# A change to a kernel

A Trainium2 kernel in raw Bass. Each change is traced through the code before it is run; then its result is given, and at the end why.

## The inputs

From the reference program:

~~~python
D_MODEL = 1024
BATCH = 1
SEQ = 512
DEPTH = 2
DEC_BATCH = 8
DEC_SEQ = 8
PAST_LEN = 1024
PAGE_SIZE = 128
HEAD_DIM = 64
GLA_HEADS = D_MODEL // 256
GLA_DV = 64
GLA_DK = 32
GLA_RANK = 16
GLA_TAU = 16.0
HGRN_HEADS = D_MODEL // 256
HGRN_DK = 64
HGRN_DV = 64
ATT_HEADS = D_MODEL // 128
DILATED_GROUPS = ((128, 1), (512, 4), (2048, 16))
WINDOW_MAX = 2048
ROT_DIM = HEAD_DIM // 4
ROPE_THETA = 500000.0
CHUNK = 64
D_FF = 2816
N_EXPERTS = 8
TOP_K = 2
D_FF_EXPERT = 1408
EPS = 1e-6
MIX_WIDTH = GLA_HEADS * GLA_DV + HGRN_HEADS * HGRN_DV + ATT_HEADS * HEAD_DIM
IN_SPLITS = (
    GLA_HEADS * GLA_DK,
    GLA_HEADS * GLA_DK,
    GLA_HEADS * GLA_DV,
    GLA_RANK,
    GLA_HEADS * GLA_DV,
    HGRN_HEADS * HGRN_DK,
    HGRN_HEADS * HGRN_DK,
    HGRN_HEADS * HGRN_DV,
    HGRN_HEADS * HGRN_DV,
    ATT_HEADS * HEAD_DIM,
    ATT_HEADS * HEAD_DIM,
    ATT_HEADS * HEAD_DIM,
)
N_IN = sum(IN_SPLITS)
N_DENSE = (DEPTH + 1) // 2
N_MOE = DEPTH // 2
~~~

The reference program's inputs, by name, type and shape:

~~~text
x_prompt: float32 [1, 512, 1024]
x_sample: float32 [8, 8, 1024]
state_gla: float32 [2, 8, 4, 32, 64]
state_hgrn: float32 [2, 8, 4, 64, 64]
cache_k_win: float32 [2, 8, 1024, 8, 64]
cache_v_win: float32 [2, 8, 1024, 8, 64]
norm_mix_g: float32 [2, 1024]
w_in: float32 [2, 1024, 3344]
gla_w_gate_up: float32 [2, 16, 128]
gla_b_gate: float32 [2, 128]
gla_norm_g: float32 [2, 64]
hgrn_lb_logits: float32 [2, 256]
hgrn_norm_g: float32 [2, 64]
attn_q_norm_g: float32 [2, 64]
attn_k_norm_g: float32 [2, 64]
w_out: float32 [2, 1024, 1024]
norm_ffn_g: float32 [2, 1024]
ffn_w_gate: float32 [1, 1024, 2816]
ffn_w_up: float32 [1, 1024, 2816]
ffn_w_down: float32 [1, 2816, 1024]
moe_w_router: float32 [1, 1024, 8]
moe_w_gate: float32 [1, 8, 1024, 1408]
moe_w_up: float32 [1, 8, 1024, 1408]
moe_w_down: float32 [1, 8, 1408, 1024]
~~~

## The kernel

This version passes the check below. Parts that the changes do not touch are left out, as marked.

~~~python
from contextlib import ExitStack
import numpy as np
import concourse.bass as bass
from concourse import mybir
F32 = mybir.dt.float32
F32R = mybir.dt.float32r
U32 = mybir.dt.uint32
ALU = mybir.AluOpType
ACT = mybir.ActivationFunctionType
AX = mybir.AxisListType
P = 128
D_MODEL, SEQ, DEPTH, NB, DEC, PAST = 1024, 512, 2, 8, 8, 1024
NS = NB * DEC
T = SEQ + NS
HALF = T // 2
KC = D_MODEL // P
TT = SEQ // P
EPS = 1e-6
HEADS_A = HEADS_B = 4
DK_A, DK_B, DV, DH = 32, 64, 64, 64
# ... lines 21 to 23 left out
FE = 11
EXPERTS = (2, 8)
# ... lines 26 to 28 left out
R = 6
SLOT = FE * P
# ... lines 31 to 48 left out
NFEAT = sum(HAS_W)
NV = 8
U_IN = NV + NFEAT
U_OUT = KC
U_EXP = 2 * FE + KC
RING0 = [0, U_IN + U_OUT + EXPERTS[0] * U_EXP]
NVU = NV - 2
UD0 = [0, NVU + U_OUT + EXPERTS[0] * U_EXP]
UD_ITEMS = UD0[1] + NVU + U_OUT
# ... lines 58 to 64 left out
N_ROW = 1 + SUB
ITEM_AT = {x: n for n, x in enumerate(ITEMS)}
CAP = 160
N_EXP = 8
# ... lines 69 to 86 stand in the diff
          ("mask8", NS), ("ident", P), ("bones", P),
          ("rot", P), ("reset", T), ("maskb", NB), ("riota", 8), ("before", P), ("slots", MAX_ITEMS), ("tokens", TT + 1), ("heads4", 4), ("heads2", 2),
          ("to_row", P + BLK - 1), ("of_row16", P), ("of_row8", NS)]
COFF, _o = {}, 0
# ... lines 91 to 160 left out
    return np.ascontiguousarray(np.concatenate([c[n].astype(np.float32) for n, _ in CONSTS], 1))
def build(nc, d):
    ctx = ExitStack()
    with ctx:
        def sb(name, cols):
            return ctx.enter_context(nc.sbuf_tensor(name, [P, cols], F32))
        def sem(name):
            return ctx.enter_context(nc.semaphore(name))
        def tiles(ap, n):
            return ap.rearrange("p (n t) -> p n t", n=n)
        X = tiles(sb("residual", KC * T), KC)
        ring = tiles(sb("weight_ring", R * SLOT), R)
        C = sb("constants", NCONST)
        const = {n: C[:, o:o + w] for n, (o, w) in COFF.items()}
# ... lines 175 to 178 left out
        item_tab = ctx.enter_context(nc.sbuf_tensor("item_table", [1, MAX_ITEMS + 2], mybir.dt.int32))
        N_LIN, N_SCR = 13 * T, 12736
        N_PROJ = 7 * T
        with ExitStack() as over:
            over.enter_context(nc.sbuf_tensor("below_proj_1", [P, (TT + 1) * D_MODEL + N_LIN], F32))
            Ph = tiles(over.enter_context(nc.sbuf_tensor("proj_in_hi", [P, KC * T], F32R)), KC)
            over.enter_context(nc.sbuf_tensor("below_proj_2", [P, 8 * T + N_PROJ], F32))
            Pl = tiles(over.enter_context(nc.sbuf_tensor("proj_in_lo", [P, KC * T], F32R)), KC)
            Uh, Ul = (tiles(over.enter_context(nc.sbuf_tensor(n, [P, 2 * 1024], F32R)), 2) for n in ("proj_weights_hi", "proj_weights_lo"))
        with ExitStack() as over:
            Hh, Hl = (tiles(over.enter_context(nc.sbuf_tensor(n, [P, KC * T], F32R)), KC) for n in ("ffn_in_hi", "ffn_in_lo"))
# ... lines 190 to 195 stand in the diff
        G = tiles(LIN[:, 9 * T:13 * T], 4)
        H = tiles(sb("normed_or_mixed", KC * T), KC)
        mix = H
        qk_ = sb("attn_qk", 8 * T)
        QK = tiles(qk_, 8)
        SCR = sb("scratch", N_SCR)
# ... lines 202 to 204 left out
        def carve(base, *sizes):
            out, o = [], 0
            for s in sizes:
                out.append(base[:, o:o + s])
                o += s
            return out
# ... lines 211 to 241 left out
        S = H[:, 4:8, :].rearrange("p a t -> p (a t)")[:, 0:CT * 4 * DV].rearrange("p (c k v) -> p c k v", c=CT, k=4)
# ... lines 243 to 255 left out
        N_STEP = TT * (AH // 2)
        PTs = tiles(pt_, 2)
        Os = LIN[:, 7168:7168 + P]
        Qs = LIN[:, 6144:7168].rearrange("p (b h q) -> p b h q", b=NB, h=4)
# ... lines 260 to 278 stand in the diff
        xd = nc.dram_tensor("normed_rows", (T + CAP, D_MODEL), F32, kind="Internal").ap()
        tab = nc.dram_tensor("slot_table", ((MAX_ITEMS + 1) * CAP, 2), U32, kind="Internal").ap()
        ps = ctx.enter_context(nc.psum_tensor("ps", [P, 8, 512], F32))
        def pair(k):
# ... lines 283 to 285 left out
        router_in = sem("router_in")
        x_in, c_in, rest_in, w_land = [sem(f"x_in{i}") for i in range(4)], sem("vectors_in"), sem("consts_in"), [sem(f"weights_in{i}") for i in range(R)]
        s0_in = [sem("gla_state_in"), sem("hgrn_state_in")]
        piece_in = [sem(f"cache_piece_in{i}") for i in range(NPC)]
        stored_s, shifted = sem("states_out"), sem("caches_shifted")
        stored_kv = sem("new_kv_out")
        lb_exp, lb_ready, eps_ready, kt_zero = (sem(n) for n in ("lb_exp", "lb_ready", "eps_ready", "kt_zeroed"))
        sq_ready, sq_used, rinv_ready, h_ready = (sem(n) for n in ("sq_ready", "sq_used", "rinv_ready", "h_ready"))
        h_odd = sem("odd_h_lo_ready")
        v_ready, v_half = sem("v_ready"), sem("v_product")
        unit_done, pe_job, act_job, dve_job = (sem(n) for n in ("unit_done", "pe_job", "act_job", "dve_job"))
        out_evac = sem("out_evac")
        dch, ach = sem("dve_chain"), sem("act_chain")
        lf_abs, lf_ready = sem("lf_abs"), sem("logf_ready")
# ... lines 300 to 306 left out
        upd_done, s_ready, vbd_ready, vbd_used, supd_done, sn_ready = (sem(n) for n in (
            "upd_done", "s_ready", "vbd_ready", "vbd_used", "supd_done", "sn_ready"))
        o_done, osq_ready, oss_done, orinv_ready, mixl_ready = (sem(n) for n in (
            "o_done", "osq_ready", "oss_done", "orinv_ready", "mixl_ready"))
        sc_done, sc_free, mx_ready, p_ready, pn_ready, pt_ps, pt_ready, pv_done, mixc_ready = (sem(n) for n in (
            "sc_done", "sc_free", "mx_ready", "p_ready", "pn_ready", "pt_ps", "pt_ready", "pv_done", "mixc_ready"))
        qs_ready, spv_half, os_ready, os_turned = (sem(n) for n in ("qs_ready", "spv_half", "sample_out_ready", "sample_out_turned"))
        ssc_done, ssc_free, smx_ready, sp_ready, spt_ps, spt_ready, spv_done, smix_ready = (sem(n) for n in (
            "ssc_done", "ssc_free", "smx_ready", "sp_ready", "spt_ps", "spt_ready", "spv_done", "smix_ready"))
        sig_ready = sem("sig_ready")
        pf_ready, phi_ready, uhi_ready, u_split = (sem(n) for n in (
            "proj_float_ready", "proj_hi_ready", "proj_weights_hi_ready", "proj_weights_split"))
        hf_ready, hhi_ready, whi_ready, w_split, prod_ready, hidhi_ready, hidlo_ready = (sem(n) for n in (
            "h_float_ready", "h_hi_ready", "weights_hi_ready", "weights_split", "hidden_float", "hidden_hi", "hidden_lo"))
        xtok_ps, xtok_ready, htok_ps, htok_ready, rexp, rexp_done, chosen, ranked, coded, items_ready = (
            sem(n) for n in ("xtok_ps", "xtok_ready", "htok_ps", "htok_ready", "gate_diff", "gate_exp", "chosen", "ranked",
                             "coded", "items_ready"))
        lt_done, lt_ready, rl_done = sem("logits_by_expert"), sem("logits_by_expert_copied"), sem("logits_done")
        spare_in, xd_in, tab_in = sem("spare_rows_in"), sem("normed_rows_out"), sem("slot_table_filled")
# ... lines 326 to 334 stand in the diff
        def pf_ffn(L):
            return PF0[L] + U_OUT
        released = []
        for L in range(DEPTH):
            for half in range(2):
# ... lines 340 to 346 stand in the diff
            n = piece_order.index((b, part))
            return L * len(piece_order) + n, n % NPC
        last_piece, piece_count = {}, {}
        uses, user = [0] * NPC, [None] * NPC
        for L in range(DEPTH):
            for b, part in piece_order:
                m, slot = cache_piece(L, b, part)
# ... lines 354 to 357 left out
        def piece_landed(eng, L, b, part):
            m, slot = cache_piece(L, b, part)
            eng.wait_ge(piece_in[slot], 16 * piece_count[m])
            return pieces[slot]
        Y_FIRST = 16 * (TT + 1 + 1)
# ... lines 363 to 366 left out
        def _(sp):
# ... lines 368 to 386 left out
            for L in range(DEPTH):
# ... lines 388 to 405 left out
                for u in range(U_OUT):
# ... lines 407 to 410 left out
                    if u == R - 1:
# ... lines 412 to 417 left out
                        for at, (b, part) in enumerate(piece_order):
# ... lines 419 to 422 left out
                            m, slot = cache_piece(L, b, part)
                            if at >= NPC:
                                _, bb, pp = last_piece[m]
                                sp.wait_ge((ssc_done, ssc_done, spv_half, spv_done)[pp], L * NB + bb + 1)
                            if part < 2:
                                sp.dma_start(tiles(pieces[slot], 2), d["kcache"][L, b][:, 2 * part:2 * part + 2]).then_inc(piece_in[slot], 16)
                            else:
                                k = 4 * (part - 2)
                                sp.dma_start(tiles(pieces[slot], 4), d["vcache"][L, b][:, k:k + 4]).then_inc(piece_in[slot], 16)
# ... lines 432 to 434 left out
                with sp.Fori(0, EXPERTS[L]) as e:
                    for j in range(U_EXP):
                        s = (base_ring + j) % R
                        sp.wait_ge(unit_done, e * U_EXP + (base_ud + j - R + 1))
                        if j < 2 * FE:
                            src = d["w_gu"][bass.ds(e * (2 * FE) + j, 1)].rearrange("o p c -> (o p) c")
                            sp.dma_start(ring[:, s, 0:1024], src).then_inc(w_land[s], 16)
                            if j % 2 == 0 and j < 20:
                                shift(e * 5 + (3 + j // 4), (j // 2) % 2)
                        else:
                            src = d["w_dn"][bass.ds(e * KC + (j - 2 * FE), 1)].rearrange("o p c -> (o p) c")
# ... lines 446 to 451 stand in the diff
                sp.dma_start(d["y"][tt * P:tt * P + rows], X_tok[0:rows, tt, :]).then_inc(y_first, 16)
            for tt in range(TT + 1):
# ... lines 454 to 473 stand in the diff
        def _(pool):
            pool.wait_ge(rest_in, 16)
            for L in range(DEPTH):
                for c in range(KC):
                    pool.wait_ge(phi_ready, L * KC + c + 1)
                    nc.gpsimd.tensor_tensor(Pl[:, c, :], sq[:, c % 4, :], Ph[:, c, :], ALU.subtract).then_inc(h_ready, 1)
                for u in range(2):
                    pool.wait_ge(*released[RING0[L] + U_IN + u - R])
# ... lines 482 to 572 left out
            def load_slots(rows):
                for st, w in PART:
                    pool.dma_start(got[st][0:w], rows(st * P, w)).then_inc(rows_in, 16)
            def fetch():
                for st, w in PART:
                    nc.gpsimd.indirect_dma_start(XT[st][0:w], None, xd, by_rows(got[st][0:w, 0:1])).then_inc(x_land, 16)
            def add_rows(done):
                for st, w in PART:
                    nc.gpsimd.indirect_dma_start(d["y"], by_rows(put[st][0:w, 0:1]), YT[st][0:w], None,
                                                 compute_op=ALU.add).then_inc(done, 16)
# ... lines 583 to 590 left out
            load_slots(lambda o, w: tab[o:o + w])
            pool.wait_ge(rows_in, 32)
            pool.wait_ge(xd_in, 16 * (TT + 1))
            fetch()
# ... lines 595 to 623 stand in the diff
        @block.scalar
        def _(act):
            chain = [0]
            def link(op):
# ... lines 628 to 630 left out
            def norm(k, buf, out, wait_x, between=lambda c: None):
                for c in range(KC):
# ... lines 633 to 636 left out
                    nc.scalar.activation(buf[:, c % 4, :], X[:, c, :], ACT.Square).then_inc(sq_ready, 1)
                act.wait_ge(sq_used, KC * k + KC)
                link(nc.scalar.activation(split(out), pair(0), ACT.Ln, bias=eps_col, scale=1.0 / D_MODEL))
                nc.scalar.activation(out, out, ACT.Exp, scale=-0.5).then_inc(rinv_ready, 1)
# ... lines 641 to 644 left out
            for L in range(DEPTH):
# ... lines 646 to 663 left out
                for n in range(10):
# ... lines 665 to 668 left out
                    half, tt = n // 5, n % 5
# ... lines 670 to 674 left out
                for n, (kind, i) in enumerate(JOBS):
# ... lines 676 to 686 left out
                    src = pair((n + 1) % 4)
# ... lines 688 to 816 left out
                if L == 0:
# ... lines 818 to 821 left out
                    for e in range(EXPERTS[0]):
# ... lines 823 to 825 left out
                        for j in range(U_EXP):
# ... lines 827 to 829 left out
                            if j < 2 * FE and j % 2 == 0:
                                act.wait_ge(unit_done, e * U_EXP + (ud_ffn(0) + j + 1))
                                if i >= 2:
                                    act.wait_ge(prod_ready, e * FE + (i - 1))
                                nc.scalar.activation(split(ft[:, i % 2, :]), pair(j % 4), ACT.Silu).then_inc(sig_ready, 1)
                            elif j < 2 * FE:
                                act.wait_ge(prod_ready, e * FE + (i + 1))
                                nc.scalar.activation(hidh[:, i, :], ft[:, 2 + i % 2, :], ACT.Copy).then_inc(hidhi_ready, 1)
            for tt in range(TT + 1):
                rows = P if tt < TT else NS
                act.wait_ge(xtok_ps, tt + 1)
                k = 2 + 2 * (tt % 3)
                nc.scalar.activation(X_tok[0:rows, tt, :].rearrange("p (a c) -> p a c", a=2), ps[0:rows, k:k + 2, :],
                                     ACT.Copy).then_inc(xtok_ready, 1)
            act.wait_ge(stored_kv, 2 * 16 * (2 + 2 * NB))
            for tt in range(TT + 1):
                rows = P if tt < TT else NS
                act.wait_ge(htok_ps, tt + 1)
                k = 2 * (tt % 2)
                nc.scalar.activation(H_tok[0:rows, tt, :].rearrange("p (a c) -> p a c", a=2), ps[0:rows, 4 + k:6 + k, :],
# ... lines 850 to 890 stand in the diff
                for a in range(2):
                    op = nc.tensor.matmul(out_pair[:, a, :], w, rhs[:, a * HALF:a * HALF + HALF], start=k == 0, stop=k == kn - 1)
                return op
            def gemm3(out, w, r, k, kn):
# ... lines 895 to 897 left out
            def landed(n):
                pe.wait_ge(w_land[n % R], 16 * (n // R + 1))
                return ring[:, n % R, :]
            def split_unit(n, kn):
                L = n >= RING0[1]
                u = n - RING0[L]
                pe.wait_ge(u_split, L * U_IN + u + 1)
# ... lines 905 to 913 left out
            for L in range(DEPTH):
# ... lines 915 to 973 left out
                        nc.tensor.transpose(ps[:, 1, c * P:c * P + P], kd[:, c * P:c * P + P], const["ident"])
# ... lines 975 to 977 left out
                    nc.tensor.transpose(ps[0:NS, KDS_BANK[ct], o:o + P], kd[:, SEQ:T], const["ident"]).then_inc(kdt_ps, 1)
# ... lines 979 to 1136 left out
                                op = nc.tensor.transpose(ps[:, 4 + h, kb * P:kb * P + P], Pp[i][:, h, kb * P:kb * P + P], const["ident"])
# ... lines 1138 to 1148 left out
                            nc.tensor.transpose(ps[:, 3 + c // 4, (c % 4) * P:(c % 4) * P + P], Ps[:, q, c:PAST:8], const["ident"])
                        nc.tensor.transpose(ps[0:NS, 5, 0:P], Ps[:, q, PAST:PAST + NS], const["ident"]).then_inc(spt_ps, 1)
                    if b >= 2:
                        pe.wait_ge(os_ready, NB * L + b - 1)
                        nc.tensor.transpose(ps[:, 6 + b % 2, 0:P], Os, const["ident"]).then_inc(os_turned, 1)
# ... lines 1154 to 1200 left out
                def ffn_products(j, k, kn, w):
                    src = (Hh, Hl) if j < 2 * FE else (hidh, hidl)
# ... lines 1203 to 1264 left out
                op = nc.tensor.transpose(ps[0:rows, 2, tt * 8:tt * 8 + 8], LT[:, tt * P:tt * P + rows], const["ident"][0:8, 0:8])
# ... lines 1266 to 1270 left out
            nc.tensor.matmul(ps[:, 0, 0:40], const["before"], M, start=True, stop=True, skip_group_check=True)
            for t2 in range(TT + 1):
                n = TT + 1 - t2
                op = nc.tensor.matmul(ps[:, 0, t2 * 8 + 8:48].rearrange("p (n e) -> p n e", e=8), const["ones"],
                                      M[:, t2 * 8:t2 * 8 + 8].rearrange("p (o e) -> p o e", o=1).to_broadcast([P, n, 8]),
                                      start=False, stop=True, skip_group_check=True)
            op.then_inc(ranked, 1)
# ... lines 1278 to 1328 stand in the diff
            n_chain = [0]
            def link(op):
                op.then_inc(dch, 1)
                n_chain[0] += 1
                dve.wait_ge(dch, n_chain[0])
# ... lines 1334 to 1338 left out
            v.tensor_tensor(LB[:, 26:28], l1, LB[:, 28:30], ALU.subtract).then_inc(lb_ready, 1)
# ... lines 1340 to 1355 left out
            for L in range(DEPTH):
# ... lines 1357 to 1371 left out
                for n, (kind, i) in enumerate(JOBS):
# ... lines 1373 to 1384 left out
                    src = pair((n + 1) % 4)
# ... lines 1386 to 1643 left out
            lg, eq, first, second, both, code = t3(0), t3(40), t3(95), t3(135), t3(176), t3(216)
# ... lines 1645 to 1689 left out
            of_item = RW[0:1, 320 + MAX_ITEMS * 8:320 + MAX_ITEMS * 9]
            link(v.tensor_reduce(of_item, tab, AX.X, ALU.add))
            link(v.tensor_scalar(of_item, of_item, float(N_EXP - 1), None, ALU.min))
            v.tensor_copy(item_tab[0:1, 0:MAX_ITEMS], of_item)
# ... lines 1694 to 1708 stand in the diff
        k, n = w.shape
        return f(w.reshape(k // P, P, n // P, P).transpose(2, 1, 0, 3).reshape(n // P, P, k))
    out = {"consts": shape_constants()}
    no_slots = np.zeros(((MAX_ITEMS + 1) * CAP, 2), np.uint32)
# ... lines 1713 to 1731 left out
    out["w_out"] = np.stack([unit(i["w_out"][L]) for L in range(DEPTH)])
    half = FE * P
    gates, ups, downs = [], [], []
    for h in range(2):
# ... lines 1736 to 1745 stand in the diff
    out["lb_logits"] = f(i["hgrn_lb_logits"].reshape(DEPTH, 2, P).transpose(2, 0, 1).reshape(P, 4))
    cols = []
    for L in range(DEPTH):
        cols += [i["norm_mix_g"][L].reshape(KC, P).T, i["norm_ffn_g"][L].reshape(KC, P).T, i["gla_b_gate"][L].reshape(P, 1)]
# ... lines 1750 to 1786 left out
~~~

## The check

Each version is built for the chip and then run in the instruction-level simulator with its race detector on. The run must end, and the outputs must be finite and agree with the reference within bounds. A version can fail by a data race, a semaphore race, a deadlock, NaN or inf, wrong values, a read of memory that it has not written, or a refusal by the build. The simulator fills memory that was never written with NaN and refuses most reads of bytes that still belong to an earlier tile. The race detector takes semaphore waits and drains, with what follows from them, as order. Queue order serves between TensorE's matmuls and transposes, except in the row-tile case below; on another engine it does not order a compute instruction's write after an earlier compute instruction's read, whatever the distance. It also counts as data races, when nothing orders them, two engines on one PSUM bank and 32-partition quadrant, reads included; two matmuls from different row tiles of one tiling mode into one bank and quadrant; and two Pool instructions in which different Q7 cores both read or both write the same 16 partitions, the cores being counted from each operand's start partition. A wait on an engine's compute instruction covers its earlier compute instructions. Most reads of SBUF or PSUM bytes last written under another tensor's name are refused, padding included.

## Change 1, to the kernel above

~~~diff
--- before.py
+++ after.py
@@ -69,18 +69,19 @@
 PER_EXP = -(-T // CAP)
 MAX_ITEMS = N_EXP + 2 * T // CAP
 CAP2 = CAP - P
-UNITS = []
-for _f in range(FE + 1):
-    if _f < FE:
-        UNITS += [("gate", _f), ("up", _f)]
-    if _f >= 1:
-        UNITS.append(("down", _f - 1))
-U_ITEM = len(UNITS)
+CH = FE * P // 4
+HID = 2 * CH
+TURNED = (range(0, HID // P), range(HID // P, FE))
+U_FIRST = 2 * KC + len(TURNED[0])
+U_BODY = 2 * KC + FE
+NR = 9
+NW = 3
+assert U_BODY % NR == 0 and U_FIRST % NW == 0 and (U_BODY - U_FIRST) % R == 0
+UNIT_WIDTH = [4 * CH] * KC + [D_MODEL] * len(TURNED[1]) + [4 * CH] * KC + [D_MODEL] * len(TURNED[0])
+FIRST_WIDTH = UNIT_WIDTH[0:KC] + UNIT_WIDTH[KC + len(TURNED[1]):]
 NSPLIT = 3
 AHEAD = 2
 assert U_EXP % NSPLIT == 0
-UNIT_AT = {u: n for n, u in enumerate(UNITS)}
-SLOT_USES = [len(range(s, U_ITEM, R)) for s in range(R)]
 CT = 3
 CT_HEADS = (4, 2, 2)
 CONSTS = [("ones", P), ("lnc", SEQ), ("smask", PAST), ("smask_new", NB * NS), ("cos", T), ("sin", T), ("mask16", P),
@@ -190,6 +191,12 @@
             hidh, hidl = (tiles(over.enter_context(nc.sbuf_tensor(n, [P, FE * T], F32R)), FE) for n in ("hidden_hi", "hidden_lo"))
             ft = tiles(over.enter_context(nc.sbuf_tensor("ffn_temps", [P, 4 * T], F32)), 4)
             Wh, Wl = (tiles(over.enter_context(nc.sbuf_tensor(n, [P, NSPLIT * SLOT], F32R)), NSPLIT) for n in ("weights_hi", "weights_lo"))
+        with ExitStack() as over:
+            over.enter_context(nc.sbuf_tensor("below_expert_1", [P, (TT + 1) * D_MODEL + N_LIN + KC * T + 64], F32))
+            HTh, HTl = (tiles(over.enter_context(nc.sbuf_tensor(n, [P, FE * P], F32R)), FE) for n in ("hidden_turned_hi", "hidden_turned_lo"))
+            over.enter_context(nc.sbuf_tensor("below_expert_2", [P, 8 * T - 64 - 2 * FE * P], F32))
+            EWh, EWl = (tiles(over.enter_context(nc.sbuf_tensor(n, [P, NW * SLOT], F32R)), NW) for n in ("expert_weights_hi", "expert_weights_lo"))
+            Xh, Xl = (tiles(over.enter_context(nc.sbuf_tensor(n, [P, KC * P], F32R)), KC) for n in ("item_in_hi", "item_in_lo"))
         V = tiles(sb("values", (TT + 1) * D_MODEL), TT + 1)
         LIN = sb("linear", N_LIN)
         Q, K, B = (tiles(LIN[:, i * 3 * T:(i + 1) * 3 * T], 3) for i in range(3))
@@ -260,19 +267,26 @@
         sqf = tiles(LIN[:, 4096:4096 + 4 * T], 4)
         rinv_f = LIN[:, 4096 + 4 * T:4096 + 5 * T]
         H_tok = V
-        xg_, hidg_, tg_, yt_ = carve(SCR, KC * CAP, FE * CAP, 2 * CAP, KC * CAP)
-        Xg, hidg, tg, Yt = tiles(xg_, KC), tiles(hidg_, FE), tiles(tg_, 2), tiles(yt_, KC)
+        x_few = tiles(SCR[:, 2 * NW * SLOT + 2 * KC * P:2 * NW * SLOT + 2 * KC * P + KC * CAP2], KC)
+        ht_few = tiles(qk_[:, 64 + 2 * FE * P:64 + 2 * FE * P + FE * CAP2], FE)
+        FEW_AT = HID // P * CAP2 + CAP2
+        hid_rows = [LIN[0:w, n * FE * P:(n + 1) * FE * P] for n, w in enumerate((P, CAP - P))]
+        gate_a, gate_b, gate_few = carve(LIN[:, 2 * FE * P:2 * FE * P + 3 * CH], CH, CH, CH)
         X_tok = tiles(LIN[:, 0:(TT + 1) * D_MODEL], TT + 1)
         XT = [H_tok[:, st, :] for st in range(2)]
         RW = LIN[:, 5120:5120 + 512]
         WRT = LIN[:, 7040:7104]
         LT = LIN[0:8, 5696:5696 + T]
         h_ = H.rearrange("p a t -> p (a t)")
+        x_ = X.rearrange("p a t -> p (a t)")
+        first_slot = (RING0[1] + U_IN + U_OUT) % R
+        by_use = [ring[:, (first_slot + q) % R, :] for q in range(R)] + [x_[:, q * SLOT:q * SLOT + SLOT] for q in range(NR - R)]
+        slots = [by_use[(q + U_FIRST) % NR] for q in range(NR)]
         YT = [h_[:, st * D_MODEL:(st + 1) * D_MODEL] for st in range(2)]
         slot_of = qk_[:, 0:16].bitcast(U32)
         pick_f = qk_[:, 16:16 + 4 * (TT + 1)].rearrange("p (r t c) -> p r t c", r=2, c=2)
         pick_u = qk_[:, 16:16 + 4 * (TT + 1)].bitcast(U32).rearrange("p (r t c) -> p r t c", r=2, c=2)
-        got = [qk_[:, 40 + 2 * st:42 + 2 * st].bitcast(U32) for st in range(2)]
+        got, kept = ([qk_[:, o + 2 * st:o + 2 + 2 * st].bitcast(U32) for st in range(2)] for o in (40, 48))
         put = [qk_[:, 44 + 2 * st:46 + 2 * st].bitcast(U32) for st in range(2)]
         slot_w = [qk_[:, 45 + 2 * st:46 + 2 * st] for st in range(2)]
         PART = ((0, P), (1, CAP2))
@@ -326,9 +340,14 @@
         y_first, y_added, last_added = sem("residual_rows_out"), sem("item_rows_added"), sem("last_item_rows_added")
         pool_at = sem("pool_program_at")
         rows_in, x_land, put_ready = sem("item_slots_in"), sem("item_rows_in"), sem("item_slots_kept")
-        silu_ready, hid_ready, yt_ready, ytok_ps, ytok_ready = (sem(n) for n in (
-            "silu_ready", "hid_ready", "yt_ready", "ytok_ps", "ytok_ready"))
-        xg_ps, xg_ready = sem("item_rows_turned"), sem("item_in_ready")
+        ew_in = [sem(f"expert_unit_in{q}") for q in range(NR)]
+        ew_hi, ew_split = sem("expert_unit_hi"), sem("expert_unit_split")
+        silu_ready, hid_ready, ht_ps, ht_hi, ht_ready = (sem(n) for n in (
+            "gates_ready", "hidden_rows_ready", "hidden_in_psum", "hidden_rounded", "hidden_split"))
+        xg_ps, xg_hi, xg_ready = sem("item_rows_turned"), sem("item_rounded"), sem("item_split")
+        xg_few, hid_few = sem("item_few_rows_copied"), sem("hidden_few_rows_copied")
+        put_moved = sem("item_slots_moved")
+        ytok_ready = sem("item_out_rows")
         block = ctx.enter_context(nc.Block())
         def ud_ffn(L):
             return UD0[L] + NVU + U_OUT
@@ -340,7 +359,17 @@
                 released += [(unit_done, UD0[L] + 3 * half + u + 1) for u in range(3)] + [(v_half, 10 * L + 5 * half + 5)]
             released += [(pe_job, L * NJ + n + 1) for n in range(NJ) if HAS_W[n]]
             released += [(unit_done, UD0[L] + NVU + u + 1) for u in range(U_OUT + (EXPERTS[0] * U_EXP if L == 0 else 0))]
-        landings = [len(range(s, len(released), R)) for s in range(R)]
+        def item_unit(before, j):
+            return j if before is None else before * U_BODY + (U_FIRST + j)
+        def unit_slot(before, j):
+            return (j + NR - U_FIRST % NR if before is None else j) % NR
+        def unit_landed(eng, before, j):
+            q = unit_slot(before, j)
+            if before is None:
+                eng.wait_ge(ew_in[q], 16 * ((j + NR - U_FIRST % NR) // NR + (q >= NR - U_FIRST % NR)))
+            else:
+                eng.wait_ge(ew_in[q], before * (16 * U_BODY // NR) + 16 * ((U_FIRST + NR - U_FIRST % NR) // NR + j // NR + (q >= NR - U_FIRST % NR)))
+            return slots[q]
         piece_order = [(b - (part >= 2), part) for b in range(NB + 1) for part in range(4)
                        if 0 <= b - (part >= 2) < NB]
         def cache_piece(L, b, part):
@@ -446,6 +475,26 @@
                             sp.dma_start(ring[:, s, :], src).then_inc(w_land[s], 16)
             sp.wait_ge(unit_done, UD0[1] + NVU + 1)
             sp.dma_start(WRT, d["w_router"]).then_inc(router_in, 16)
+            def load_unit(before, j, kind, src):
+                n = item_unit(before, j)
+                if before is None and j < R:
+                    sp.wait_ge(unit_done, UD_ITEMS - R + j + 1)
+                elif before is None and j < NR:
+                    sp.wait_ge(xtok_ps, TT + 1)
+                    sp.wait_ge(h_ready, 4 * KC)
+                else:
+                    sp.wait_ge(unit_done, n + (UD_ITEMS - (NR - 1)))
+                w = 4 * CH if kind == "gu" else D_MODEL
+                q = unit_slot(before, j)
+                sp.dma_start(slots[q][:, 0:w], src.rearrange("o p c -> (o p) c")).then_inc(ew_in[q], 16)
+            def gate_up_rows(before, j0, x, half):
+                for k in range(KC):
+                    load_unit(before, j0 + k, "gu", d["w_gu_moe"][bass.ds(x * (2 * KC) + (half * KC + k), 1)])
+            def down_rows(before, j0, x, half):
+                for m, f in enumerate(TURNED[half]):
+                    load_unit(before, j0 + m, "dn", d["w_dn_moe"][bass.ds(x * FE + f, 1)])
+            for k in range(R):
+                load_unit(None, k, "gu", d["w_gu_moe"][k:k + 1])
             for tt in range(TT + 1):
                 rows = P if tt < TT else NS
                 sp.wait_ge(xtok_ready, tt + 1)
@@ -454,20 +503,24 @@
                 rows = P if tt < TT else NS
                 sp.wait_ge(htok_ready, tt + 1)
                 sp.dma_start(xd[tt * P:tt * P + rows], H_tok[0:rows, tt, :]).then_inc(xd_in, 16)
-            sp.wait_ge(unit_done, UD_ITEMS)
+            for k in range(R, KC):
+                load_unit(None, k, "gu", d["w_gu_moe"][k:k + 1])
+            for k in range(KC):
+                load_unit(None, KC + k, "gu", d["w_gu_moe"][KC + k:KC + k + 1])
+            for m, f in enumerate(TURNED[0]):
+                load_unit(None, 2 * KC + m, "dn", d["w_dn_moe"][f:f + 1])
             sp.wait_ge(items_ready, 1)
-            n_items = sp.value_load(item_tab[0:1, MAX_ITEMS:MAX_ITEMS + 1], min_val=N_EXP, max_val=MAX_ITEMS)
-            with sp.Fori(0, n_items) as i:
-                x = sp.value_load(item_tab[0:1, bass.ds(i, 1)], min_val=0, max_val=N_EXP - 1)
-                for j, (kind, f) in enumerate(UNITS):
-                    s = j % R
-                    last = j - R if j >= R else max(range(s, U_ITEM, R)) - U_ITEM
-                    sp.wait_ge(unit_done, i * U_ITEM + (UD_ITEMS + last + 1))
-                    if kind == "down":
-                        src = d["w_dn_moe"][bass.ds(x * FE + f, 1)]
-                    else:
-                        src = d["w_gu"][bass.ds(x * (2 * FE) + (EXPERTS[0] * 2 * FE + 2 * f + (kind == "up")), 1)]
-                    sp.dma_start(ring[:, s, 0:1024], src.rearrange("o p c -> (o p) c")).then_inc(w_land[s], 16)
+            last_item = sp.value_load(item_tab[0:1, MAX_ITEMS + 1:MAX_ITEMS + 2], min_val=N_EXP - 1, max_val=MAX_ITEMS - 1)
+            with sp.Fori(0, last_item) as before:
+                xp = sp.value_load(item_tab[0:1, bass.ds(before, 1)], min_val=0, max_val=N_EXP - 1)
+                x = sp.value_load(item_tab[0:1, bass.ds(before + 1, 1)], min_val=0, max_val=N_EXP - 1)
+                gate_up_rows(before, 0, x, 0)
+                down_rows(before, KC, xp, 1)
+                gate_up_rows(before, KC + len(TURNED[1]), x, 1)
+                down_rows(before, 2 * KC + len(TURNED[1]), x, 0)
+            for m, f in enumerate(TURNED[1]):
+                g = (N_EXP - 1) * FE + f
+                load_unit(last_item, m, "dn", d["w_dn_moe"][g:g + 1])
             sp.wait_ge(shifted, 16 * 2 * DEPTH * NB)
             sp.wait_ge(last_added, 32)
         @block.gpsimd
@@ -595,29 +648,36 @@
             pool.wait_ge(y_first, Y_FIRST)
             pool.wait_ge(items_ready, 1)
             last_item = pool.value_load(item_tab[0:1, MAX_ITEMS + 1:MAX_ITEMS + 2], min_val=N_EXP - 1, max_val=MAX_ITEMS - 1)
-            def item(i, before):
+            def keep_slots(i, before):
+                pool.sem_inc(pool_at, 1)
                 if before is not None:
-                    pool.wait_ge(x_land, i * 32 + 32)
-                    pool.wait_ge(ytok_ready, i)
+                    for st, w in PART:
+                        op = nc.gpsimd.tensor_copy(put[st][0:w], kept[st][0:w])
+                    op.then_inc(put_moved, 1)
+                    pool.wait_ge(put_moved, i)
                     pool.sem_inc(pool_at, 1)
-                    add_rows(y_added)
-                    pool.wait_ge(y_added, before * 32 + 32)
-                    pool.sem_inc(pool_at, 1)
-                else:
-                    pool.wait_ge(x_land, 32)
                 for st, w in PART:
-                    op = nc.gpsimd.tensor_copy(put[st][0:w], got[st][0:w])
+                    op = nc.gpsimd.tensor_copy(kept[st][0:w], got[st][0:w])
                 op.then_inc(put_ready, 1)
                 pool.wait_ge(put_ready, i + 1)
+            def item(i, before):
+                pool.wait_ge(x_land, i * 32 + 32)
+                keep_slots(i, before)
                 load_slots(lambda o, w: tab[bass.ds(i * CAP + (CAP + o), w)])
                 pool.wait_ge(rows_in, i * 32 + 64)
                 pool.wait_ge(xg_ps, i + 1)
                 pool.sem_inc(pool_at, 1)
                 fetch()
+                if before is not None:
+                    pool.wait_ge(ytok_ready, i)
+                    pool.sem_inc(pool_at, 1)
+                    add_rows(y_added)
+                    pool.wait_ge(y_added, before * 32 + 32)
             item(0, None)
             with pool.Fori(0, last_item) as before:
                 item(before + 1, before)
             pool.wait_ge(x_land, last_item * 32 + 64)
+            keep_slots(last_item + 1, last_item)
             pool.wait_ge(ytok_ready, last_item + 1)
             pool.sem_inc(pool_at, 1)
             add_rows(last_added)
@@ -850,41 +910,67 @@
                                      ACT.Copy).then_inc(htok_ready, 1)
             act.wait_ge(rexp, 1)
             nc.scalar.activation(RW[:, 80:85], RW[:, 80:85], ACT.Exp).then_inc(rexp_done, 1)
-            def copy_xg(count):
+            def round_unit(before, j, w):
+                slot = unit_landed(act, before, j)
+                if not (before is None and j < NW):
+                    act.wait_ge(unit_done, item_unit(before, j) + (UD_ITEMS - NW + 1))
+                nc.scalar.activation(EWh[:, j % NW, 0:w], slot[:, 0:w], ACT.Copy).then_inc(ew_hi, 1)
+            for j in range(NW):
+                round_unit(None, j, FIRST_WIDTH[j])
+            def copy_in(count):
                 act.wait_ge(xg_ps, count)
-                for k in range(0, KC, 3):
-                    m = min(3, KC - k)
-                    op = nc.scalar.activation(Xg[:, k:k + m, :], ps[:, 5 + k // 3, 0:m * CAP].rearrange("p (k s) -> p k s", k=m), ACT.Copy)
-                op.then_inc(xg_ready, 1)
-            def copy_tok(count):
-                act.wait_ge(ytok_ps, count)
-                act.wait_ge(put_ready, count)
-                for (st, w), bank in zip(PART, (5, 0)):
-                    op = nc.scalar.activation(YT[st][0:w].rearrange("p (a c) -> p a c", a=2), ps[0:w, bank:bank + 2, :], ACT.Copy,
-                                              scale=slot_w[st][0:w])
+                for b in range(2):
+                    nc.scalar.activation(Xh[:, 4 * b:4 * b + 4, :], tiles(ps[:, 3 + b, :], 4), ACT.Copy).then_inc(xg_hi, 1)
+                nc.scalar.activation(x_few, tiles(ps[:, 2, FEW_AT:FEW_AT + KC * CAP2], KC), ACT.Copy).then_inc(xg_few, 1)
+            def copy_out(count):
+                act.wait_ge(put_ready, count + 1)
+                nc.scalar.activation(YT[0].rearrange("p (a c) -> p a c", a=2), ps[:, 5:7, :], ACT.Copy, scale=slot_w[0])
+                for c in range(4):
+                    r = slice(32 * c, 32 * c + 32)
+                    op = nc.scalar.activation(YT[1][0:CAP2, 256 * c:256 * c + 256], ps[r, 7, 0:256], ACT.Copy, scale=slot_w[1][0:CAP2])
                 op.then_inc(ytok_ready, 1)
-            def item(i, before):
-                for f in range(FE):
-                    act.wait_ge(unit_done, i * U_ITEM + (UD_ITEMS + UNIT_AT[("up", f)] + 1))
-                    if f >= 2:
-                        act.wait_ge(hid_ready, i * FE + (f - 1))
-                    nc.scalar.activation(tg[:, f % 2, :], ps[:, 3 + f % 2, 0:CAP], ACT.Silu).then_inc(silu_ready, 1)
-                    if f == 0 and before is not None:
-                        copy_tok(i)
-                act.wait_ge(unit_done, i * U_ITEM + (UD_ITEMS + UNIT_AT[("up", FE - 1)] + 1))
-                copy_xg(i + 2)
-                act.wait_ge(unit_done, i * U_ITEM + (UD_ITEMS + U_ITEM))
-                for k in range(0, KC, 3):
-                    m = min(3, KC - k)
-                    op = nc.scalar.activation(Yt[:, k:k + m, :], ps[:, k // 3, 0:m * CAP].rearrange("p (k s) -> p k s", k=m), ACT.Copy)
-                op.then_inc(yt_ready, 1)
-            copy_xg(1)
+            def gates(before, j):
+                act.wait_ge(unit_done, item_unit(before, j) + (UD_ITEMS + 1))
+                nc.scalar.activation(gate_a, ps[:, 0, 0:CH], ACT.Silu).then_inc(silu_ready, 1)
+                nc.scalar.activation(gate_b, ps[:, 1, 0:CH], ACT.Silu).then_inc(silu_ready, 1)
+                nc.scalar.activation(gate_few[0:DH], ps[0:DH, 4, 0:CH], ACT.Silu).then_inc(silu_ready, 1)
+            def copy_hidden(step, half):
+                act.wait_ge(ht_ps, step + 1)
+                for b in range(2):
+                    f = TURNED[half][4 * b:4 * b + 4]
+                    nc.scalar.activation(HTh[:, f[0]:f[-1] + 1, :], tiles(ps[:, b, 0:len(f) * P], len(f)), ACT.Copy).then_inc(ht_hi, 1)
+                f = TURNED[half]
+                nc.scalar.activation(ht_few[:, f[0]:f[-1] + 1, :], tiles(ps[:, 2, 0:len(f) * CAP2], len(f)), ACT.Copy).then_inc(hid_few, 1)
+            def item(before):
+                first = before is None
+                i = 0 if first else before + 1
+                n_units, n_prev = (U_FIRST, 0) if first else (U_BODY, len(TURNED[1]))
+                gated = (KC - 1, 2 * KC + n_prev - 1)
+                turned = (KC - 1 if first else KC + 1, 2 * KC + n_prev + 1)
+                for j in range(n_units):
+                    if j in gated:
+                        gates(before, j)
+                    w = (FIRST_WIDTH if first else UNIT_WIDTH) + UNIT_WIDTH
+                    round_unit(before, j + NW, w[j + NW])
+                    if j in turned:
+                        half = turned.index(j)
+                        copy_hidden(i * 2 + half, half)
+                        if half:
+                            copy_in(i + 2)
+                    if j == KC + n_prev - 1 and not first:
+                        copy_out(i)
+            copy_in(1)
+            act.wait_ge(y_first, Y_FIRST)
             act.wait_ge(items_ready, 1)
             last_item = act.value_load(item_tab[0:1, MAX_ITEMS + 1:MAX_ITEMS + 2], min_val=N_EXP - 1, max_val=MAX_ITEMS - 1)
-            item(0, None)
+            item(None)
             with act.Fori(0, last_item) as before:
-                item(before + 1, before)
-            copy_tok(last_item + 1)
+                item(before)
+            for m in range(len(TURNED[1])):
+                if m + NW < len(TURNED[1]):
+                    round_unit(last_item, m + NW, D_MODEL)
+            act.wait_ge(unit_done, item_unit(last_item, len(TURNED[1]) - 1) + (UD_ITEMS + 1))
+            copy_out(last_item + 1)
         @block.tensor
         def _(pe):
             def gemm(out_pair, w, rhs, k, kn):
@@ -1278,51 +1364,76 @@
             def gather(count):
                 pe.wait_ge(x_land, count * 32)
                 for k in range(KC):
-                    o = (k % 3) * CAP
-                    nc.tensor.transpose(ps[:, 5 + k // 3, o:o + P], XT[0][:, k * P:k * P + P], const["ident"])
+                    nc.tensor.transpose(ps[:, 3 + k // 4, k % 4 * P:k % 4 * P + P], XT[0][:, k * P:k * P + P], const["ident"])
                 for k in range(KC):
-                    o = (k % 3) * CAP
-                    op = nc.tensor.transpose(ps[:, 5 + k // 3, o + P:o + CAP], XT[1][0:CAP2, k * P:k * P + P], const["ident"][0:CAP2, 0:CAP2])
+                    o = FEW_AT + k * CAP2
+                    op = nc.tensor.transpose(ps[:, 2, o:o + CAP2], XT[1][0:CAP2, k * P:k * P + P], const["ident"][0:CAP2, 0:CAP2])
                 op.then_inc(xg_ps, 1)
-            def transpose_out(count):
-                pe.wait_ge(yt_ready, count)
+            PASSES = ((0, 0), (0, 1), (1, 0))
+            def rows_by_weights(before, j, x, few, outs, few_out, first, last):
+                pe.wait_ge(ew_split, item_unit(before, j) + 1)
+                w, whole = [t[:, j % NW, :] for t in (EWh, EWl)], slots[unit_slot(before, j)]
+                c = few_out.shape[-1]
+                for o, out in outs:
+                    for n, (a, b) in enumerate(PASSES):
+                        nc.tensor.matmul(out, x[a], w[b][:, o:o + out.shape[-1]], start=first and n == 0, stop=last and n == 2)
+                for m in range(4):
+                    op = nc.tensor.matmul(few_out[32 * m:32 * m + 32], few, whole[:, m * c:m * c + c], start=first, stop=last)
+                op.then_inc(unit_done, 1)
+            def gate_up(before, j0):
                 for k in range(KC):
-                    nc.tensor.transpose(ps[:, 5 + k // 4, (k % 4) * P:(k % 4) * P + P], Yt[:, k, 0:P], const["ident"])
-                for k in range(KC):
-                    op = nc.tensor.transpose(ps[0:CAP2, k // 4, (k % 4) * P:(k % 4) * P + P], Yt[:, k, P:CAP], const["ident"])
-                op.then_inc(ytok_ps, 1)
-            def item(i, before):
-                pe.wait_ge(xg_ready, i + 1)
-                for j, (kind, f) in enumerate(UNITS):
-                    s = j % R
-                    if kind == "down" and f == 0 and before is not None:
-                        pe.wait_ge(ytok_ready, i)
-                    if (kind, f) == ("down", KC):
+                    rows_by_weights(before, j0 + k, [x[:, k, :] for x in (Xh, Xl)], x_few[:, k, :],
+                                    [(c * CH, ps[:, c, 0:CH]) for c in range(4)], ps[:, 4, 0:CH], k == 0, k == KC - 1)
+            def down(before, j, f):
+                rows_by_weights(before, j, [x[:, f, :] for x in (HTh, HTl)], ht_few[:, f, :],
+                                [(512 * n, ps[:, 5 + n, :]) for n in range(2)], ps[:, 7, 0:256], f == 0, f == FE - 1)
+            def turn_hidden(step, half):
+                pe.wait_ge(hid_ready, step + 1)
+                for k, f in enumerate(TURNED[half]):
+                    nc.tensor.transpose(ps[:, k // 4, k % 4 * P:k % 4 * P + P], hid_rows[0][:, f * P:f * P + P], const["ident"])
+                for k, f in enumerate(TURNED[half]):
+                    op = nc.tensor.transpose(ps[:, 2, k * CAP2:k * CAP2 + CAP2], hid_rows[1][:, f * P:f * P + P], const["ident"][0:CAP2, 0:CAP2])
+                op.then_inc(ht_ps, 1)
+            def item(before):
+                first = before is None
+                i = 0 if first else before + 1
+                pe.wait_ge(xg_ready, i * 2 + 2)
+                pe.wait_ge(xg_few, i + 1)
+                if not first:
+                    pe.wait_ge(ht_ready, before * 4 + 4)
+                    pe.wait_ge(hid_few, before * 2 + 2)
+                gate_up(before, 0)
+                j = KC
+                if not first:
+                    for m, f in enumerate(TURNED[1]):
+                        if m == 2:
+                            turn_hidden(i * 2, 0)
+                        down(before, j + m, f)
+                    j += len(TURNED[1])
+                else:
+                    turn_hidden(0, 0)
+                pe.wait_ge(ht_ready, i * 4 + 2)
+                pe.wait_ge(hid_few, i * 2 + 1)
+                gate_up(before, j)
+                j += KC
+                if not first:
+                    pe.wait_ge(ytok_ready, i)
+                for m, f in enumerate(TURNED[0]):
+                    if m == 2:
+                        turn_hidden(i * 2 + 1, 1)
                         gather(i + 2)
-                    pe.wait_ge(w_land[s], i * (16 * SLOT_USES[s]) + 16 * (landings[s] + j // R + 1))
-                    w = ring[:, s, 0:1024].rearrange("p (k c) -> p k c", k=KC)
-                    if kind != "down":
-                        if f >= 2:
-                            pe.wait_ge(hid_ready, i * FE + (f - 1))
-                        o = CAP * (kind == "up")
-                        for k in range(KC):
-                            op = nc.tensor.matmul(ps[:, 3 + f % 2, o:o + CAP], w[:, k, :], Xg[:, k, :], start=k == 0, stop=k == KC - 1)
-                    else:
-                        pe.wait_ge(hid_ready, i * FE + (f + 1))
-                        for k in range(KC):
-                            op = nc.tensor.matmul(ps[:, k // 3, (k % 3) * CAP:(k % 3) * CAP + CAP], w[:, k, :], hidg[:, f, :],
-                                                  start=f == 0 and k % 3 == 0, stop=f == FE - 1, skip_group_check=True)
-                    op.then_inc(unit_done, 1)
-                    if (kind, f) == ("up", 0) and before is not None:
-                        transpose_out(i)
+                    down(before, j + m, f)
             idle_products(100, 1)
             gather(1)
             pe.wait_ge(items_ready, 1)
             last_item = pe.value_load(item_tab[0:1, MAX_ITEMS + 1:MAX_ITEMS + 2], min_val=N_EXP - 1, max_val=MAX_ITEMS - 1)
-            item(0, None)
+            item(None)
             with pe.Fori(0, last_item) as before:
-                item(before + 1, before)
-            transpose_out(last_item + 1)
+                item(before)
+            pe.wait_ge(ht_ready, last_item * 4 + 4)
+            pe.wait_ge(hid_few, last_item * 2 + 2)
+            for m, f in enumerate(TURNED[1]):
+                down(last_item, m, f)
         @block.vector
         def _(dve):
             v = nc.vector
@@ -1694,15 +1805,60 @@
             v.tensor_copy(item_tab[0:1, MAX_ITEMS:MAX_ITEMS + 1], upto[0:1, 7:8])
             v.tensor_scalar(item_tab[0:1, MAX_ITEMS + 1:MAX_ITEMS + 2], upto[0:1, 7:8], -1.0, None, ALU.add).then_inc(items_ready, 1)
             dve.wait_ge(coded, 1)
+            for j in range(NW):
+                q = unit_slot(None, j)
+                dve.wait_ge(ew_hi, j + 1)
+                v.tensor_tensor(EWl[:, j, :], slots[q], EWh[:, j, :], ALU.subtract).then_inc(ew_split, 1)
             dve.wait_ge(items_ready, 1)
             last_item = dve.value_load(item_tab[0:1, MAX_ITEMS + 1:MAX_ITEMS + 2], min_val=N_EXP - 1, max_val=MAX_ITEMS - 1)
-            def item(i):
-                for f in range(FE):
-                    dve.wait_ge(silu_ready, i * FE + (f + 1))
-                    v.tensor_tensor(hidg[:, f, :], tg[:, f % 2, :], ps[:, 3 + f % 2, CAP:2 * CAP], ALU.mult).then_inc(hid_ready, 1)
-            item(0)
+            def remainder(before, j, w):
+                q = unit_slot(before, j)
+                dve.wait_ge(ew_hi, item_unit(before, j) + 1)
+                v.tensor_tensor(EWl[:, j % NW, 0:w], slots[q][:, 0:w], EWh[:, j % NW, 0:w], ALU.subtract).then_inc(ew_split, 1)
+            def hidden(step, half):
+                o = half * HID
+                few = hid_rows[1]
+                dve.wait_ge(silu_ready, step * 3 + 1)
+                v.tensor_tensor(hid_rows[0][:, o:o + CH], ps[:, 2, 0:CH], gate_a, ALU.mult)
+                dve.wait_ge(silu_ready, step * 3 + 2)
+                v.tensor_tensor(hid_rows[0][:, o + CH:o + HID], ps[:, 3, 0:CH], gate_b, ALU.mult)
+                dve.wait_ge(silu_ready, step * 3 + 3)
+                v.tensor_tensor(few[:, o:o + CH], ps[64:96, 4, 0:CH], gate_few[0:32], ALU.mult)
+                v.tensor_tensor(few[:, o + CH:o + HID], ps[96:128, 4, 0:CH], gate_few[32:64], ALU.mult).then_inc(hid_ready, 1)
+            def hidden_remainder(step, half):
+                for b in range(2):
+                    f = TURNED[half][4 * b:4 * b + 4]
+                    dve.wait_ge(ht_hi, step * 2 + b + 1)
+                    v.tensor_tensor(HTl[:, f[0]:f[-1] + 1, :], tiles(ps[:, b, 0:len(f) * P], len(f)), HTh[:, f[0]:f[-1] + 1, :],
+                                    ALU.subtract).then_inc(ht_ready, 1)
+            def in_remainder(count):
+                for b in range(2):
+                    dve.wait_ge(xg_hi, count * 2 + b - 1)
+                    v.tensor_tensor(Xl[:, 4 * b:4 * b + 4, :], tiles(ps[:, 3 + b, :], 4), Xh[:, 4 * b:4 * b + 4, :],
+                                    ALU.subtract).then_inc(xg_ready, 1)
+            def item(before):
+                first = before is None
+                i = 0 if first else before + 1
+                n_units, n_prev = (U_FIRST, 0) if first else (U_BODY, len(TURNED[1]))
+                gated = (KC - 1, 2 * KC + n_prev - 1)
+                turned = (KC - 1 if first else KC + 1, 2 * KC + n_prev + 1)
+                for j in range(n_units):
+                    if j in gated:
+                        hidden(i * 2 + gated.index(j), gated.index(j))
+                    w = (FIRST_WIDTH if first else UNIT_WIDTH) + UNIT_WIDTH
+                    remainder(before, j + NW, w[j + NW])
+                    if j in turned:
+                        half = turned.index(j)
+                        hidden_remainder(i * 2 + half, half)
+                        if half:
+                            in_remainder(i + 2)
+            in_remainder(1)
+            item(None)
             with dve.Fori(0, last_item) as before:
-                item(before + 1)
+                item(before)
+            for m in range(len(TURNED[1])):
+                if m + NW < len(TURNED[1]):
+                    remainder(last_item, m + NW, D_MODEL)
 def lay_inputs(i):
     f = np.ascontiguousarray
     def unit(w):
@@ -1736,10 +1892,10 @@
         gates.append(i["ffn_w_gate"][0][:, h * half:(h + 1) * half])
         ups.append(i["ffn_w_up"][0][:, h * half:(h + 1) * half])
         downs.append(i["ffn_w_down"][0][h * half:(h + 1) * half])
-    gates += list(i["moe_w_gate"][0])
-    ups += list(i["moe_w_up"][0])
     out["w_gu"] = np.concatenate([np.stack([unit(g), unit(u)], 1).reshape(2 * FE, P, D_MODEL) for g, u in zip(gates, ups)], 0)
     out["w_dn"] = np.concatenate([unit(w) for w in downs], 0)
+    moe = np.stack([i["moe_w_gate"][0].reshape(N_EXP, KC, P, 2, HID), i["moe_w_up"][0].reshape(N_EXP, KC, P, 2, HID)], 4)
+    out["w_gu_moe"] = f(moe.transpose(0, 3, 1, 2, 4, 5).reshape(N_EXP * 2 * KC, P, 2 * HID))
     out["w_dn_moe"] = f(i["moe_w_down"][0].reshape(N_EXP * FE, P, D_MODEL))
     out["w_router"] = f(i["moe_w_router"][0].reshape(KC, P, 8).transpose(1, 0, 2).reshape(P, 64))
     out["w_up"] = f(i["gla_w_gate_up"].transpose(1, 0, 2).reshape(RANK, DEPTH * P))
~~~

### Trace

1. Hunks in order.
 - Constants: CH = 352, HID = 704, TURNED = blocks 0-4 and 5-10, U_FIRST = 21, U_BODY = 27, NR = 9, NW = 3.
 - Overlays: HTh/HTl over `attn_qk`; EWh/EWl and Xh/Xl over `scratch`.
 - Views: `x_few`, `ht_few`, `FEW_AT`, `hid_rows`, `gate_*`, nine `slots` (six ring, three in the residual), `kept`.
 - Semaphores: `ew_in[9]`, `ew_hi`, `ew_split`, `ht_*`, `xg_*`, `hid_few`, `put_moved`; unit helpers.
 - SP: unit loads. Pool: `keep_slots`, with the add moved after the fetch.
 - ACT: rounding, gates, `copy_hidden`, `copy_in`, `copy_out`.
 - PE: tokens become the stationary operand. Banks 0-4 hold gate/up, 5-7 down; turns go to 0-2, gather to 2-4.
 - DVE: remainders and hidden products. Host: `w_gu_moe`.

2. Space and shapes.
 - The asserts hold: 27 % 9 = 0, 21 % 3 = 0, 6 % 6 = 0.
 - In scratch, 2·3·1408 = 8448, plus 2·1024 = 10496, plus `x_few` 256 = 10752, below 12736.
 - In `attn_qk`, 64 + 2816 + 352 = 3232, below 4608; the overlay then skips to scratch with 8T - 64 - 2816.
 - Three residual slots take 4224 of 4608 columns.
 - The host transpose gives (expert, half, k, p, gate/up, 704), so a row is gate 704 then up 704. This matches chunks c = 0..3 of 352. Shapes close.

3. Slots. Is unit j of the first item in the right place? q = (j + 6) % 9 and `slots[q] = by_use[(q + 21) % 9]`, which is `by_use[j]`. For j = 0, q = 6 and the wait is 16·(6//9 + 1) = 16. For j = 3, q = 0 and the wait is 16·(9//9 + 0) = 16. For before = 0, j = 0: q = 0, with units 3, 12 and 21 on it, and the wait is 0 + 16·(27//9 + 0) = 48. That is the third landing, so counts agree. Reload of unit n waits `unit_done, n + (UD_ITEMS - 8)`, meaning unit n-9 is complete. PE consumed that unit after `ew_split`, which itself follows `ew_hi`, so ACT and DVE reads are covered too.

4. Rounded weights. `round_unit` for unit n waits until unit n-3 is done, before rewriting `EWh[j % 3]`; DVE follows through `ew_hi`. U_FIRST and U_BODY are multiples of 3, so the buffer index is continuous across items. In the body, ACT at j = 7 runs `gates` and then rounds unit 10; PE turns the hidden rows after units 8 and 9, and needs unit 10 only after that. ACT at j = 9 rounds unit 12 after unit 9 and then copies the hidden rows. No cycle appears.

5. Small-row matmuls. `few_out[32 * m:32 * m + 32]` puts each output at column tile 32m with K = 128. The Trainium skill's PSUM page says `first_mm` clears bits per bank and per written quadrant, so four starts in bank 4 on four quadrants do not disturb each other. Bank 7 is the same. Banks 5-7 stay open from block 0 to block 10 across a loop trip; meanwhile PE writes only banks 0-4, so the partial sums survive. In `hidden`, DVE takes one PSUM operand and one SBUF operand, both on quadrant starts. This is legal.

6. Output and slots. `copy_out(i)` sits after `round_unit` for unit 16 of the body, whose wait covers unit 13, the last down unit of the previous item. It also waits `put_ready, i + 1`. Pool reaches that increment after the preceding `y_added` wait, so YT and `put` are free. `kept` is rewritten only after `put_moved`. PE waits `ytok_ready, i` before the next down group starts. Closed.

7. First turn of a step. `turn_hidden(step, 0)` writes banks 0, 1 and 2 after `hid_ready`. That increment follows DVE's reads of banks 2-4 and, through `silu_ready`, ACT's reads of 0, 1 and 4. Before the second `gate_up`, PE waits `ht_ready, i * 4 + 2` and `hid_few, i * 2 + 1`. Hence ACT's bank 2 read and DVE's bank 0/1 reads are complete before PE writes again. This side closes.

8. Second turn. Is the same protection present there? PE runs
 `turn_hidden(i * 2 + 1, 1)`
 `gather(i + 2)`
 back to back when m == 2. The turn ends with `op.then_inc(ht_ps, 1)`. Its small transposes write bank 2, columns 0 to 6·32 = 192. ACT then runs `copy_hidden(i * 2 + 1, 1)`: `act.wait_ge(ht_ps, step + 1)`, copies from banks 0 and 1, and then
 `nc.scalar.activation(ht_few[...], tiles(ps[:, 2, 0:len(f) * CAP2], len(f)), ACT.Copy).then_inc(hid_few, 1)`,
 a read of bank 2 on all 128 partitions.

9. Meanwhile PE is in `gather(i + 2)`. For i = 0 its sole wait is `pe.wait_ge(x_land, 64)`. Eight transposes go to banks 3 and 4, then eight write `ps[:, 2, o:o + CAP2]` with o from FEW_AT = 192 up to 448. Bytes are disjoint from ACT's columns 0-191, but bank 2 and all four quadrants are the same.

10. Can `x_land` supply the order? The second landing comes from Pool's `item(0, None)`, whose `fetch()` waits `xg_ps, 1` and `rows_in`. Neither depends on `ht_ps` or `hid_few` of step 1; the fetch can finish before the second turn begins. PE's next `hid_few` wait is at the following item's start (`before * 2 + 2`), after `gather`. In the other direction, ACT waits only `ht_ps`, raised before the gather; its `xg_ps` wait stands in `copy_in`, after the bank 2 read. No path orders the pair either way.

11. The check counts two engines on one PSUM bank and quadrant as a race, reads included. The skill's PSUM page says the same: bank and quadrant matter, not addresses, and disjoint columns still collide, returning wrong data to the reader. The missing order recurs at every item, first in item 0.

12. Remaining gather banks. Bank 3 was last read by DVE and bank 4 by ACT and DVE, all before `hid_ready`, on which the second turn waits. `copy_in` and `in_remainder` hand banks 3 and 4 from ACT to DVE through `xg_hi`. These close, so bank 2 is the only overlap among them.

13. Forecast. Layout, slot counts and handshakes close where printed. The pair in steps 8 to 10, PE's gather transposes into bank 2 against ACT's `ht_few` copy out of bank 2, has no ordering on any schedule and is met in the first item. The expected failure is a data race reported as a PSUM bank conflict. An unseen build refusal is the lesser alternative.

Verdict before the run: it fails with a data race (chance of passing: 8 in 100).

### Result

The version failed with a data race.

~~~text
PsumBankConflict: PSUM bank conflict (core 0): Activation READ(ps) and the earlier PE WRITE(ps) both use PSUM bank 2, partitions 0-31, and nothing orders them: the earlier instruction is PE instruction #8695 and engine Activation is only synchronized with PE instructions through #8679.
Prior Instruction I-13179 :  PE Matmult out=[dt.float32@ps_set+1440:[[4096, 128], [1, 32]]] in=[dt.float32@constants_set+3520:[[4985, 32], [1, 32]], dt.float32@values_set+1920:[[5120, 32], [1, 128]]] start_tensor_calc=True stop_tensor_calc=True is_transpose=True tile_size=(32, 128) tile_position=(0, 0)  update:S[item_rows_turned]++1
Current Instruction I-3226 : ACT Activation out=[dt.float32@attn_qk_set+3040:[[4608, 128], [1, 192]]] in=[dt.float32@ps_set+1024:[[4096, 128], [1, 192]], 0, 1, 0] func=ActivationFunctionType.Copy  update:S[hidden_few_rows_copied]++1
~~~

## Trying a fix

Steps 8 to 10 found this fault. The message's PE write at ps+1440, under `item_rows_turned`, is the gather's small transpose into bank 2; the Activation read at ps+1024, 192 columns wide, is the `ht_few` copy that raises `hidden_few_rows_copied`. PE must wait for that second-half count before gathering.

~~~diff
--- before.py
+++ after.py
@@ -1422,4 +1422,5 @@
                     if m == 2:
                         turn_hidden(i * 2 + 1, 1)
+                        pe.wait_ge(hid_few, i * 2 + 2)
                         gather(i + 2)
                     down(before, j + m, f)
~~~

`copy_hidden` raises `hid_few` once per step, so step `i * 2 + 1` brings it to `i * 2 + 2`, after the bank 2 read. Before that copy ACT needs only `ht_ps` and the completion of the second down unit, both issued by PE before the new wait, so no cycle forms. `gather(1)` is untouched. The remaining risk is a fault in the loop trips or the tail that the first item hid. Chance of passing: 84 in 100.

The patched version passed the check.

The run confirms that the added `hid_few` wait orders the pair, and the whole item loop passed; the patched version was not run on a chip. The patch cures the fault with more order than needed: the eight transposes into banks 3 and 4 wait too and lose their overlap with ACT's copies. Between `gather`'s loops the wait would hold only bank 2's. "ACT needs only `ht_ps` and the completion of the second down unit" omits `unit_landed`'s wait on `ew_in`, whose load needs only an earlier unit of PE.

## Why change 1 failed

The rule is in the check and on the Trainium skill's PSUM page: bank and quadrant count, not columns. Before the change `gather` wrote banks 5 to 7. Bank 7, and in the first item banks 5 and 6 too, had last been read by `copy_xg`, and PE had waited for `xg_ready` at the item's start. In later items banks 5 and 6 had last been read by `copy_tok`, and PE had waited for `ytok_ready` before the first down unit.

By the PSUM page a chip is exposed too: a TensorE write overlapping a ScalarE read raises `PSUM_COLLISION` and mostly corrupts the read. Whether the two overlap depends on timing (not run).

The trace in hindsight. Steps 8 to 10 decided it and hold. The passing run supports step 10: one wait on `hid_few` before the gather was the missing order. Step 12's clearing of banks 3 and 4 recounts correctly and is consistent with the patched version. No decisive step rested on left-out lines.

To carry over. When two TensorE results are packed into one PSUM bank and quadrant at disjoint columns, check that another engine's read of the first is ordered against the writes of the second: either the writes wait for the read, or the read waits for the writes.
